# A change to a kernel

A Trainium2 kernel in Tile. Each change is traced through the code before it is run; then its result is given, and at the end why.

## The inputs

From the reference program:

~~~python
D_MODEL = 2048
BATCH = 1
SEQ = 256
DEPTH = 1
PLE_DIM = 256
D_FF = 5632
RET_HEADS = 8
RET_DK = 128
RET_DV = 256
RET_CHUNK = 128
RET_THETA = 10000.0
ATT_HEADS = 16
ATT_KV_HEADS = 4
ATT_DH = 64
WINDOW = 128
ATT_BLOCK = 128
ROPE_THETA = 500000.0
ROPE_DIMS = ATT_DH // 4
LN_EPS = 1e-5
GN_EPS = 1e-5
RET_QK = RET_HEADS * RET_DK
RET_V = RET_HEADS * RET_DV
ATT_Q = ATT_HEADS * ATT_DH
ATT_KV = ATT_KV_HEADS * ATT_DH
IN_SIZES = (RET_QK, RET_QK, RET_V, RET_V, ATT_Q, ATT_KV, ATT_KV, D_MODEL, D_MODEL)
D_IN = sum(IN_SIZES)
SPLIT_POINTS = tuple(int(v) for v in np.cumsum(IN_SIZES)[:-1])
kernel_name = "hybrid_retention_swa_sink_macaron_deepnorm"
_drawn_inputs = setup_inputs
def setup_inputs(seed: int = 0) -> dict:
    key = jax.random.key(seed)
    ks = jax.random.split(key, 20)
    f32 = jnp.float32
    beta = (8.0 * DEPTH) ** -0.25
    def nrm(k, shape, scale):
        return jax.random.normal(k, shape, f32) * scale
    x = jax.random.normal(ks[0], (BATCH, SEQ, D_MODEL), f32)
    p = jax.random.normal(ks[1], (DEPTH, BATCH, SEQ, PLE_DIM), f32)
    offset = jax.random.randint(ks[2], (BATCH, 1), 0, 4096, dtype=jnp.int32)
    positions = offset + jnp.arange(SEQ, dtype=jnp.int32)[None, :]
    ln_g = 1.0 + nrm(ks[3], (DEPTH, 4, D_MODEL), 0.02)
    ln_b = nrm(ks[4], (DEPTH, 4, D_MODEL), 0.02)
    w_ffn1_gu = nrm(ks[5], (DEPTH, D_MODEL, 2 * D_FF), D_MODEL ** -0.5)
    w_ffn1_down = nrm(ks[6], (DEPTH, D_FF, D_MODEL), beta * D_FF ** -0.5)
    w_in = nrm(ks[7], (DEPTH, D_MODEL, D_IN), D_MODEL ** -0.5)
    ret_gn_g = 1.0 + nrm(ks[8], (DEPTH, RET_V), 0.02)
    att_sinks = nrm(ks[9], (DEPTH, ATT_HEADS), 1.0)
    w_ret_out = nrm(ks[10], (DEPTH, RET_V, D_MODEL), RET_V ** -0.5)
    w_att_out = nrm(ks[11], (DEPTH, ATT_Q, D_MODEL), ATT_Q ** -0.5)
    w_mix_out = nrm(ks[12], (DEPTH, D_MODEL, D_MODEL), beta * D_MODEL ** -0.5)
    w_ffn2_gu = nrm(ks[13], (DEPTH, D_MODEL, 2 * D_FF), D_MODEL ** -0.5)
    w_ffn2_down = nrm(ks[14], (DEPTH, D_FF, D_MODEL), beta * D_FF ** -0.5)
    w_ple_gate = nrm(ks[15], (DEPTH, D_MODEL, D_MODEL), D_MODEL ** -0.5)
    w_ple_proj = nrm(ks[16], (DEPTH, PLE_DIM, D_MODEL), beta * PLE_DIM ** -0.5)
    return {"x": x, "p": p, "positions": positions, "ln_g": ln_g, "ln_b": ln_b,
            "w_ffn1_gu": w_ffn1_gu, "w_ffn1_down": w_ffn1_down, "w_in": w_in,
            "ret_gn_g": ret_gn_g, "att_sinks": att_sinks, "w_ret_out": w_ret_out,
            "w_att_out": w_att_out, "w_mix_out": w_mix_out, "w_ffn2_gu": w_ffn2_gu,
            "w_ffn2_down": w_ffn2_down, "w_ple_gate": w_ple_gate, "w_ple_proj": w_ple_proj}
def setup_inputs(seed=0):
    import zlib
    import numpy as np
    out = dict(_drawn_inputs(seed))
    spreads = {}
    factors = {}
    for name, (base, spread) in spreads.items():
        noise = np.random.default_rng([zlib.crc32(name.encode()), seed]).standard_normal(out[name].shape)
        drawn = base * np.exp(spread * noise) if base else spread * noise
        out[name] = __import__('jax').numpy.asarray(drawn.astype(out[name].dtype))
    for name, factor in factors.items():
        out[name] = (out[name] * factor).astype(out[name].dtype)
    return out
~~~

## The kernel

This version passes the check below. Parts that the changes do not touch are left out, as marked.

~~~python
from contextlib import ExitStack
import concourse.bass as bass
import concourse.tile as tile
from concourse import mybir
from concourse._compat import with_exitstack
from concourse.masks import make_identity
F32 = mybir.dt.float32
F32R = mybir.dt.float32r
I32 = mybir.dt.int32
AF = mybir.ActivationFunctionType
ALU = mybir.AluOpType
PSUM = bass.MemoryType.PSUM
P = 128
S = 256
D = 2048
FF = 5632
HR, DK, DV = 8, 128, 256
HA, HKV, DH = 16, 4, 64
WINDOW = 128
ALPHA = 2.0**0.25
LN_EPS = 1e-5
GN_EPS = 1e-5
KD = D // P
KF = FF // P
HELD_MIX, HELD_END = 6, 8
FRONT = 6
FRONT_PAIRS = 3
HELD_PAIRS = 3
SLOTS = 46
SEVEN = (0, 1, 2)
SEVEN_DOWN = (6, 7, 8, 9)
BIG = 3.0e38
MAGIC = 12582912.0
INV_2PI = 0.15915494309189535
TWO_PI = (6.283203125, -1.7814338207244873e-05, -3.4824552130885422e-09, 2.489120021209601e-13)
@with_exitstack
def layer(ctx: ExitStack, tc: tile.TileContext, io):
    nc = tc.nc
    sync, act, dve, pool, pe = nc.sync, nc.scalar, nc.vector, nc.gpsimd, nc.tensor
    const = ctx.enter_context(tc.tile_pool(name="const", bufs=1))
    big = ctx.enter_context(tc.tile_pool(name="big", bufs=1))
    slots = ctx.enter_context(tc.tile_pool(name="slots", bufs=SLOTS))
    small = ctx.enter_context(tc.tile_pool(name="small", bufs=3))
    dram = ctx.enter_context(tc.tile_pool(name="dram", bufs=1, space=bass.MemoryType.DRAM))
    psum = ctx.enter_context(tc.tile_pool(name="psum", bufs=8, space=PSUM))
    def bank(name):
        return psum.tile([P, 512], F32, tag="ps", name=name)
    def banks(name):
        return [bank(name + str(j)) for j in range(2)]
    def slot(shape, dt, name):
        return slots.tile(shape, dt, tag="slot", name=name)
    def half(name):
        return slot([P, 2, 256], F32, name)
    plan = []
    def chunk_of(key):
        name, at = key[0], key[1:]
        if name.endswith("_gu"):
            j, gu, c = at
            w = io[name][2 * j : 2 * j + 2, gu, c // 2, :, c % 2 * 2 : c % 2 * 2 + 2, :]
            return w.rearrange("g p k n -> p g (k n)")
        if name[-1] == "2":
            j, c = at
            w = io[name[:-1]][j : j + 2, c // 2, :, c % 2 * 2 : c % 2 * 2 + 2, :]
            return w.rearrange("g p k n -> p g (k n)")
        return io[name][at]
    def split(dst_hi, dst_lo, src, lo_engine=None):
        act.copy(dst_hi, src)
        (lo_engine or dve).tensor_tensor(dst_lo, src, dst_hi, ALU.subtract)
    class Chunk:
        def __init__(self, key, pieces=1, queue=None):
            src = chunk_of(key)
            self.key, self.paired = key, key[0].endswith("_gu") or key[0][-1] == "2"
            self.name = "_".join(map(str, key))
            self.raw = slot(list(src.shape), F32, "r" + self.name)
            n = src.shape[2] // pieces
            self.parts = [slice(j * n, j * n + n) for j in range(pieces)]
            for at in self.parts:
                (queue or sync).dma_start(self.raw[:, :, at], src[:, :, at])
        def make_hi(self):
            self.hi, self.lo = (slot(list(self.raw.shape), F32R, w + self.name) for w in "hl")
        def make_part(self, at):
            split(self.hi[:, :, at], self.lo[:, :, at], self.raw[:, :, at])
        def make(self):
            self.make_hi()
            split(self.hi, self.lo, self.raw)
        def of(self, v, kk):
            if self.paired:
                return v.rearrange("p g (k n) -> p g k n", k=2)[:, :, kk, :]
            return v[:, kk, :]
        def columns(self, kk):
            return self.of(self.hi, kk), self.of(self.lo, kk)
    class Single:
        loads, makes, keeps, time = 1, 2, 2, 12
        def __init__(self, key):
            self.key = key
        def load(self, **how):
            self.chunk = Chunk(self.key, **how)
        def make(self):
            self.chunk.make()
    class Seven:
        loads, makes, keeps, time = 3, 6, 7, 18
        def __init__(self, key, other):
            self.key, self.other = key, other
        def load(self):
            self.a = a = Chunk(self.key)
            src = chunk_of(self.other)
            self.u, self.b = (slot([P, 2, 512], F32, w + a.name) for w in "ux")
            def shaped(x):
                return x.rearrange("p (g n) -> p g n", g=2) if a.paired else x
            self.shaped = shaped
            (b11, _), (b12, b22) = (
                [a.of(x, e) for e in range(2)] for x in (chunk_of(self.key), src)
            )
            for e in range(2):
                sync.dma_start(shaped(self.u[:, e]), b12)
            sync.dma_start(shaped(self.b[:, 0]), b22)
            pool.dma_start(shaped(self.u[:, 0]), b11, accum_op=ALU.add)
            pool.dma_start(shaped(self.u[:, 1]), b22, accum_op=ALU.add)
        def make(self):
            a, u, shaped = self.a, self.u, self.shaped
            nm = a.name
            b11, b21 = a.of(a.raw, 0), a.of(a.raw, 1)
            v = slot([P, 2, 512], F32, "v" + nm)
            t3, t2, t4 = (shaped(x) for x in (u[:, 1], v[:, 0], v[:, 1]))
            dve.tensor_tensor(t2, b11, t3, ALU.add)
            dve.tensor_tensor(t4, t2, b21, ALU.add)
            def parted(name, x):
                hi, lo = (slot([P, 2, 512], F32R, w + name + nm) for w in "hl")
                split(hi, lo, x)
                return [(hi[:, e], lo[:, e]) for e in range(2)]
            a.make()
            self.b11, self.b21 = a.columns(0), a.columns(1)
            both = slot([P, 2, 512], F32R, "b" + nm)
            self.b22 = both[:, 0], both[:, 1]
            split(both[:, 0], both[:, 1], self.b[:, 0])
            self.t1, self.t3 = parted("u", u)
            self.t2, self.t4 = parted("v", v)
    loaded, ready = [], []
    room = {"slots": 0, "used": 0, "ahead": 45, "far": 90}
    def fill():
        while True:
            queued = sum(u.time for u in ready)
            left = room["slots"] - room["used"]
            if loaded and queued < room["ahead"] and loaded[0].makes <= left:
                u = loaded.pop(0)
                u.make()
                room["used"] += u.keeps - u.loads
                ready.append(u)
                continue
            first = loaded[0] if loaded else plan[0] if plan else None
            queued += sum(u.time for u in loaded)
            if plan and queued < room["far"] and plan[0].loads + first.makes <= left:
                u = plan.pop(0)
                u.load()
                room["used"] += u.loads
                loaded.append(u)
                continue
            return
    def take(key):
        if not ready:
            fill()
        u = ready.pop(0)
        assert u.key == key, (u.key, key)
        return u
    def done(u):
        room["used"] -= u.keeps
        fill()
    def slots_for_weights(n):
        room["slots"] = n
    side = []
    lazy = []
    idle = lambda: None
    def run_side(n=1):
        for _ in range(n):
            if side:
                side.pop(0)()
        if lazy and next(lazy[0], "end") == "end":
            lazy.pop(0)
    def features_chunk(key, n_k, rhs, ps):
        c, chunks = key[-1], n_k // 4
        u = take(key)
        hi, lo = u.chunk.hi, u.chunk.lo
        def high(kk):
            k = 4 * c + kk
            for f in range(2):
                pe.matmul(
                    ps[f], hi[:, kk, f * P : (f + 1) * P], rhs(k),
                    start=k == 0, stop=k == n_k - 1,
                )
        def low(kk):
            k = 4 * c + kk
            for f in range(2):
                pe.matmul(
                    ps[f][:, :S], lo[:, kk, f * P : (f + 1) * P], rhs(k)[:, :S],
                    start=False, stop=False,
                )
        for kk in range(3):
            high(kk)
        if c < chunks - 1:
            high(3)
            for kk in range(4):
                low(kk)
        else:
            for kk in range(4):
                low(kk)
            high(3)
        done(u)
        run_side()
    def features_out(groups, n_k, rhs, before=None):
        for c in range(n_k // 4):
            if before is not None:
                before(c)
            for key, ps in groups:
                features_chunk(key + (c,), n_k, rhs, ps)
    class Sum:
        def __init__(self, ap, n):
            self.ap, self.n, self.left = ap, n, n
        def add(self, left, right):
            (ah, al), (bh, bl) = left, right
            o = self.ap
            if len(bh.shape) == 3:
                o = o.rearrange("p (g n) -> p g n", g=2)
            first = self.left == self.n
            self.left -= 1
            pe.matmul(o, al, bh, start=first, stop=False)
            pe.matmul(o, ah, bh, start=False, stop=False)
            pe.matmul(o, ah, bl, start=False, stop=self.left == 0)
    def half_of(a, t):
        return tuple(x[:, t * P : (t + 1) * P] for x in a)
    def tokens_chunk(chunk, k0, lhs, sums, ts, kks=(0, 1)):
        for t in ts:
            for kk in kks:
                sums[t].add(half_of(lhs(k0 + kk), t), chunk.columns(kk))
    def tokens_out(key, n_k, lhs, ps, n=512, before=None):
        nk = 1024 // n
        sums = [Sum(ps[t][:, :n], n_k) for t in range(2)]
        for c in range(n_k // nk):
            u = take(key + (c,))
            tokens_chunk(u.chunk, c * nk, lhs, sums, (0, 1), range(nk))
            done(u)
            run_side()
    def block_units(units, keys):
        for kind, p in units:
            if kind == "P":
                plan.extend(Single(keys(n, p)) for n in range(2))
            else:
                plan.append(Seven(keys(0, p), keys(1, p)))
    def block(name, units, keys, lhs, forms, sums, fold, before=None):
        sevens = [p for kind, p in units if kind == "S"]
        if sevens:
            p1, p6, p7, q5 = (Sum(bank(f"{name}s{j}"), len(sevens)) for j in range(4))
        for j, (kind, p) in enumerate(units):
            if before is not None:
                before(j)
            if kind == "P":
                for n in range(2):
                    u = take(keys(n, p))
# ... lines 258 to 278 left out
    def seven_forms(full, hi, lo):
        a11, a21 = (full[:, 0::2, t * P : (t + 1) * P] for t in range(2))
        a12, a22 = (full[:, 1::2, t * P : (t + 1) * P] for t in range(2))
        raw = slot([P, 8, P], F32, "sums")
        f5, f6, f7, f3 = (raw[:, 2 * j : 2 * j + 2, :] for j in range(4))
        dve.tensor_tensor(f5, a21, a22, ALU.subtract)
        dve.tensor_tensor(f7, a11, a21, ALU.subtract)
        dve.tensor_tensor(f6, f5, a11, ALU.subtract)
        dve.tensor_tensor(f3, a12, f6, ALU.add)
        split(hi, lo, raw)
        return lambda e: [(hi[:, 2 * j + e, :], lo[:, 2 * j + e, :]) for j in range(4)]
    def seven_common(p1, p6, p7, q5):
        e, w = slot([P, 2, 512], F32, "eve"), slot([P, 2, 512], F32, "evw")
        act.copy(e[:, 0], p1)
        dve.tensor_tensor(w[:, 0], e[:, 0], p6, ALU.add)
        dve.tensor_tensor(e[:, 1], w[:, 0], p7, ALU.add)
        dve.tensor_tensor(w[:, 0], q5, w[:, 0], ALU.subtract)
        dve.tensor_tensor(w[:, 1], q5, e[:, 1], ALU.subtract)
        return e, w
    def plan_features(keys, n_k):
        for c in range(n_k // 4):
            for key in keys:
                plan.append(Single(key + (c,)))
    def plan_tokens(key, n_k, nk=2):
        for c in range(n_k // nk):
            plan.append(Single(key + (c,)))
    def paired_out(key, n_k, lhs, ps, before=None):
        sums = [Sum(ps[t], n_k) for t in range(2)]
        for c in range(n_k // 2):
            if before is not None and c % 2 == 0:
                before(c // 2)
            u = take(key + (c,))
            tokens_chunk(u.chunk, 2 * c, lhs, sums, (0, 1))
            done(u)
            run_side()
# ... lines 314 to 329 left out
    def rsqrt(dst, var, n, eps):
        v = small.tile([P, 2, n], F32, tag=f"nv{n}", name="nv")
# ... lines 332 to 335 left out
        s = small.tile([P, n], I32, tag=f"ns{n}", name="ns")
        dve.tensor_scalar(s, v[:, 0].bitcast(I32), 1, None, ALU.logical_shift_right)
        y = small.tile([P, n], I32, tag=f"ny{n}", name="ny")
        dve.tensor_scalar(y, s, -1.0, float(0x5F3759DF - 2**31), ALU.mult, ALU.add)
        def square(cur, w, name):
            b = small.tile([P, n], F32, tag=f"nb{n}", name=name)
            if n == 1:
                dve.tensor_scalar(b, cur, cur, w, ALU.mult, ALU.mult)
            else:
                dve.tensor_tensor(b, cur, cur, ALU.mult)
                dve.tensor_tensor(b, b, w, ALU.mult)
            return b
        y0 = y.bitcast(F32)
        h = square(y0, v[:, 0], "nh")
        q = small.tile([P, n], F32, tag=f"nq{n}", name="nq")
        dve.scalar_tensor_tensor(q, h, 10.0 / 3.0, h, ALU.subtract, ALU.mult)
        y1 = small.tile([P, n], F32, tag=f"nc{n}", name="ncur")
        dve.scalar_tensor_tensor(y1, q, 5.0, y0, ALU.add, ALU.mult)
        b = square(y1, v[:, 1], "nb")
        dve.scalar_tensor_tensor(dst, b, 3.0, y1, ALU.subtract, ALU.mult)
    def ln_vectors(i):
        out = []
        for name in ("ln_g", "ln_b"):
            for hf in range(2):
                v = slot([P, 1024], F32, f"{name}{i}_{hf}")
                sync.dma_start(
                    v, io[name][0, i : i + 1, hf * 1024 : (hf + 1) * 1024].broadcast_to([P, 1024])
                )
                out.append(v)
        return out[:2], out[2:]
    def ln_stats(stats, i, t, eps):
        mv = small.tile([P, 2], F32, tag="mv", name=f"mv{i}{t}")
        dve.bn_aggr(mv, stats.rearrange("p a b -> p (a b)"))
        rstd = small.tile([P, 1], F32, tag="rstd", name=f"rstd{i}{t}")
        rsqrt(rstd, mv[:, 1:2], 1, eps)
        return mv, rstd
    def ln_normal(y, t, mv, rstd, g, b, k0, nk):
        x = y[k0 // 4][:, t, k0 % 4 * P : (k0 % 4 + nk) * P]
        at = slice(k0 % 8 * P, (k0 % 8 + nk) * P)
        dve.scalar_tensor_tensor(x, x, mv[:, 0:1], g[k0 // 8][:, at], ALU.subtract, ALU.mult)
        dve.scalar_tensor_tensor(x, x, rstd, b[k0 // 8][:, at], ALU.mult, ALU.add)
    def ln_turn(y, t, i, new, k0, nk, keep=None):
        ps = bank(f"lnps{i}{t}{k0}").rearrange("p (a b) -> p a b", a=4)[:, :nk]
        for j in range(nk):
            k = k0 + j
            pe.transpose(ps[:, j, :], y[k // 4][:, t, k % 4 * P : (k % 4 + 1) * P], ident)
        if keep is not None:
            full = keep[:, k0 % 4 : k0 % 4 + nk, t * P : (t + 1) * P]
            act.copy(full, ps)
            ps = full
        dst = new[:, k0 : k0 + nk, :]
        split(dst[:, :, t * P : (t + 1) * P], dst[:, :, S + t * P : S + (t + 1) * P], ps)
    class Norm:
        def __init__(self, cols, sums, combine, y, stats, i, eps, keepers=(), away=None):
            self.cols, self.sums, self.combine, self.y, self.stats = cols, sums, combine, y, stats
            self.i, self.eps, self.away = i, eps, away
            self.keep = {g: slot([P, 4, S], F32, f"keep{i}{g}") for g in keepers}
            self.mvr = {}
        def columns(self, t, n):
            sl = self.y[self.cols[n]][:, t]
            self.combine(sl, self.sums[t][n].ap)
            dve.bn_stats(self.stats[:, t, self.cols[n], :], sl)
        def normal(self, t):
            self.columns(t, len(self.cols) - 1)
            self.mvr[t] = ln_stats(self.stats[:, t], self.i, t, self.eps)
            for k0 in (0, 2):
                ln_normal(self.y, t, *self.mvr[t], *self.vectors, k0, 2)
        def more(self, t, c):
            ln_normal(self.y, t, *self.mvr[t], *self.vectors, 4 * c, 4)
        def turn(self, t, c):
            args = self.y, t, self.i, self.new
            if c < 3:
                self.more(t, c + 1)
            if c == 0:
                for k0 in (0, 2):
                    ln_turn(*args, k0, 2, self.keep.get(c))
            else:
                ln_turn(*args, 4 * c, 4, self.keep.get(c))
        def run(self, steps, lhs, turns):
            self.vectors = ln_vectors(self.i)
            if self.i < 2:
                raw, pt = slot([P, 2, S], F32, "praw"), slot([P, 2, 512], F32R, "pt")
                sync.dma_start(raw, io["pT"])
                split(pt[:, :, :S], pt[:, :, S:], raw)
                p_parts.append(pt)
            self.new = big.tile([P, KD, 512], F32R, tag="ht", name=f"ht{self.i}")
            per = len(steps) // len(self.cols)
            def of_columns(t, j):
                if (j + 1) % per == 0 and j + 1 < len(steps):
                    self.columns(t, j // per)
            def between(n):
                for c, when in enumerate(turns):
                    if n == when:
                        self.turn(0, c)
            held_out(steps, lhs, self.sums, of_columns, lambda: self.normal(0), between)
            self.normal(1)
        def put_away(self):
            if self.away is not None:
                for c in range(4):
                    sync.dma_start(self.away[c], self.y[c])
        def first(self, steps, lhs, sums, turns):
            def hook(n):
                for c, when in enumerate(turns):
                    if n == when:
                        self.turn(1, c)
            kept = []
            for j, (key, k0, n) in enumerate(steps):
                u = take(key)
                kept.append(u)
                tokens_chunk(u.chunk, k0, lhs, [sums[t][n] for t in range(2)], (0,))
                fill()
                hook(j + 1)
            for j, (key, k0, n) in enumerate(steps):
                tokens_chunk(kept[j].chunk, k0, lhs, [sums[t][n] for t in range(2)], (1,))
                done(kept[j])
                hook(len(steps) + j + 1)
            self.put_away()
    def block_stats(stats, y, col):
        for t in range(2):
            dve.bn_stats(stats[:, t, col, :], y[col][:, t])
    def load_columns(src, col, name):
        v = slot([P, 2, 512], F32, f"{name}{col}")
        sync.dma_start(v, src[col])
        return v
    pp = {}
    p_parts = []
    def put_by(blks):
        pt = p_parts.pop()
        lhs = lambda k: (pt[:, k, :S], pt[:, k, S:])
        done_blks = []
        for blk in blks:
            u = take(("w_pp", blk, 0))
            ps = banks(f"pp{blk}")
            tokens_chunk(u.chunk, 0, lhs, [Sum(b, 2) for b in ps], (0, 1))
            done(u)
            done_blks.append((blk, ps))
        for blk, ps in done_blks:
            v = slot([P, 2, 512], F32, f"pps{blk}")
            for t in range(2):
                act.copy(v[:, t], ps[t])
            pp[blk] = dram.tile([P, 2, 512], F32, name=f"ppd{blk}")
            sync.dma_start(pp[blk], v)
    ident = const.tile([P, P], F32, name="ident")
    make_identity(nc, ident)
    cst = const.tile([P, 6], F32, name="cst")
    newton = cst[:, 4:6]
    mask = const.tile([P, 384], F32, name="mask")
    gn = const.tile([P, KD], F32, name="gn")
    sink = const.tile([P, HA], F32, name="sink")
    trig = []
    ht = big.tile([P, KD, 512], F32R, tag="ht", name="xt")
    def load_constants():
        act.dma_start(cst, io["cst"])
        act.dma_start(mask, io["mask"])
        act.dma_start(gn, io["gn"])
        act.dma_start(sink, io["att_sinks"].broadcast_to([P, HA]))
    x_columns = [
        io["x"][0, :, c * 512 : (c + 1) * 512].rearrange("(t p) n -> p t n", t=2) for c in range(4)
    ]
    rows = {i: [dram.tile([P, 2, 512], F32, name=f"y{i}{c}") for c in range(4)] for i in range(2)}
    def rotary_tables():
        pos_i = slot([P, S], I32, "pos_i")
        act.dma_start(pos_i, io["positions"].broadcast_to([P, S]))
        pos = slot([P, S], F32, "pos")
        yield
        dve.tensor_copy(pos, pos_i)
        table = slot([P, 4, S], F32, "trig")
        trig.extend(table[:, j, :] for j in range(4))
        cos_r, sin_r, cos_a, sin_a = trig
        for inv, sgn, cos, sin, nm in ((0, 2, cos_r, sin_r, "r"), (1, 3, cos_a, sin_a, "a")):
            w = slot([P, 4, S], F32, "rot" + nm)
            ang, n, na, nb = (w[:, j, :] for j in range(4))
            dve.tensor_scalar(ang, pos, cst[:, inv : inv + 1], None, ALU.mult)
            dve.tensor_scalar(n, ang, INV_2PI, MAGIC, ALU.mult, ALU.add)
            dve.tensor_scalar(n, n, MAGIC, None, ALU.subtract)
            dve.tensor_scalar(na, n, 1.0 / 2048.0, MAGIC, ALU.mult, ALU.add)
            dve.tensor_scalar(na, na, MAGIC, 2048.0, ALU.subtract, ALU.mult)
            dve.tensor_tensor(nb, n, na, ALU.subtract)
            yield
            for who, j in ((na, 0), (nb, 0), (na, 1), (nb, 1), (na, 2), (nb, 2), (na, 3)):
                dve.scalar_tensor_tensor(ang, who, -TWO_PI[j], ang, ALU.mult, ALU.add)
                if who is nb:
                    yield
            yield
            dve.tensor_scalar(n, ang, 3.1415925, -3.1415925, ALU.min, ALU.max)
            yield
            act.activation(nb, n, AF.Sin)
            yield
            dve.tensor_scalar(sin, nb, cst[:, sgn : sgn + 1], None, ALU.mult)
            dve.tensor_scalar(na, ang, 1.5707963267948966, None, ALU.add)
            dve.tensor_scalar(n, na, 3.141592653589793, -6.283185307179586, ALU.is_gt, ALU.mult)
            dve.tensor_tensor(na, na, n, ALU.add)
            dve.tensor_scalar(na, na, 3.1415925, -3.1415925, ALU.min, ALU.max)
            yield
            act.activation(cos, na, AF.Sin)
            yield
    def gu_units(j):
        if j == 0:
            return [("P", p) for p in range(KD // 2)]
        plain = [("P", p) for p in range(KD // 2) if p not in SEVEN]
        out = plain[: len(plain) - len(SEVEN)]
        for a, p in zip(SEVEN, plain[len(plain) - len(SEVEN) :]):
            out += [("S", a), p]
        return out
    def gu_keys(name, j):
        return lambda n, p: (name + "_gu", j, n, p)
    def down_units():
        first = []
        for g in range(KF // 4):
            first += [("S" if g in SEVEN_DOWN else "P", 2 * g), ("P", 2 * g + 1)]
        plain = [p for p in range(KF // 2) if p // 2 not in SEVEN_DOWN]
        second = [("P", p) for p in plain[:2]]
        rest = plain[2:]
        for g in SEVEN_DOWN:
            for e in range(2):
                second += [("S", 2 * g + e), ("P", rest.pop(0))]
        return first, second + [("P", p) for p in rest[:-HELD_PAIRS]], rest[-HELD_PAIRS:]
    def down_keys(name, b):
        return lambda n, p: (name + "_down", 2 * b + n, p)
    def plan_ffn(name):
        for j in range(KF // 4):
            block_units(gu_units(j), gu_keys(name, j))
        first, second, held = down_units()
        block_units(first, down_keys(name, 0))
        block_units(second, down_keys(name, 1))
        plan.extend(Single(down_keys(name, 1)(n, p)) for n in range(2) for p in held)
    def ffn(name, i, ht, norm, keep, residual, keepers, away):
        slots_for_weights(6 if i == 0 else 24)
        rhs = lambda k: (ht[:, k, :S], ht[:, k, S:])
        raws = []
        made = {}
        def forms(p):
            return made[p // 2](p % 2)
        def turned(j, v):
            raw = slot([P, 4, S], F32, f"{name}a{j}")
            raws.append(raw)
            ps = banks(f"{name}t{j}")
            for k in range(4):
                for t in range(2):
                    at = slice(k % 2 * S + t * P, k % 2 * S + t * P + P)
                    pe.transpose(ps[k // 2][:, at], v[:, t, k * P : (k + 1) * P], ident)
            for h in range(2):
                act.copy(raw[:, 2 * h : 2 * h + 2], ps[h].rearrange("p (b n) -> p b n", b=2))
        acts = {}
        def convert(g):
            hi, lo = (slot([P, 4, S], F32R, f"{name}a{w}{g}") for w in "hl")
            split(hi, lo, raws[g])
            acts[g] = hi, lo
        for j in range(KF // 4):
            pg, pu = banks(f"{name}g{j}"), banks(f"{name}u{j}")
            units = gu_units(j)
            plain = len(units) - sum(kind == "S" for kind, p in units)
            n_of = {(0, 0): KD, (0, 1): KD, (1, 0): KD, (1, 1): KD}
            for kind, p in units:
                if kind == "S":
                    for at in ((0, 0), (0, 1), (1, 0)):
                        n_of[at] -= 1
                    n_of[1, 1] -= 2
            sums = [[Sum((pg, pu)[n][t], n_of[t, n]) for n in range(2)] for t in range(2)]
            got = []
            if norm is not None and j == 0:
                front, units = units[:FRONT_PAIRS], units[FRONT_PAIRS:]
                steps = [(gu_keys(name, 0)(n, p), 2 * p, n) for _, p in front for n in range(2)]
                norm.first(steps, rhs, sums, (2, 3, 4, 6))
            def before(u, j=j, offset=KD // 2 - len(units)):
                u += offset
                if j == 0 and norm is None and u % 2 == 0:
                    first_chunk(u // 2)
                    if u == 6:
                        slots_for_weights(24)
                    if u == 2:
                        load_constants()
                        lazy.append(rotary_tables())
                if j == 0 and u == 7:
                    for g in sorted({p // 2 for p in SEVEN}):
                        hi, lo = (slot([P, 8, P], F32R, f"{name}f{w}{g}") for w in "hl")
                        made[g] = seven_forms(keep[g], hi, lo)
                if j == KF // 4 - 1 and u in (4, 6):
                    convert(u // 2 - 2)
            block(f"{name}{j}", units, gu_keys(name, j), rhs, forms, sums, lambda *a: got.extend(seven_common(*a)), before)
            if got:
                g, v = got
                for x, ps in ((g, pg), (v, pu)):
                    for t in range(2):
                        dve.tensor_tensor(x[:, t], x[:, t], ps[t], ALU.add)
                act.activation(g, g, AF.Silu)
                dve.tensor_tensor(v, g, v, ALU.mult)
            else:
                v = slot([P, 2, 512], F32, f"{name}v{j}")
                for t in range(2):
                    act.activation(v[:, t], pg[t], AF.Silu)
                for t in range(2):
                    dve.tensor_tensor(v[:, t], v[:, t], pu[t], ALU.mult)
            later(2, lambda j=j, v=v: turned(j, v))
        stats = small.tile([P, 2, 4, 6], F32, tag="stats", name=name + "st", bufs=1)
        def others(n):
            slots_for_weights(SLOTS - 4 - n)
        lhs = lambda k: tuple(a[:, k % 4, :] for a in acts[k // 4])
        y = {}
        space = big.tile([P, 2 * len(SEVEN_DOWN), 8, P], F32R, tag="ht", name=name + "forms")
        made = {}
        first, second, held = down_units()
        n_of = {}
        for b, units in enumerate((first, second + [("P", p) for p in held])):
            s = sum(kind == "S" for kind, p in units)
            n_of[b] = {(t, n): KF - (2 * s if t and n else s) for t in range(2) for n in range(2)}
        def fold(b):
            def f(*a):
                e, w = seven_common(*a)
                for x, v in ((y[2 * b], e), (y[2 * b + 1], w)):
                    dve.scalar_tensor_tensor(x, x, 2.0 * ALPHA, v, ALU.mult, ALU.add)
            return f
        def before_unit(u):
            g = u // 2 + 2
            others(2 * KF // 4 - max(0, KF // 4 - 1 - g) + (2 if u >= 10 else 0))
            if u % 2 == 0:
                if 2 <= u < 2 + 2 * len(SEVEN_DOWN):
                    at = u // 2 - 1
                    made[SEVEN_DOWN[at]] = seven_forms(raws[SEVEN_DOWN[at]], space[:, 2 * at], space[:, 2 * at + 1])
                if g < KF // 4:
                    convert(g)
            if u in (11, 12):
                y[u - 11] = load_columns(residual, u - 11, name + "y")
        pn = [banks(f"{name}d{n}") for n in range(2)]
        sums = [[Sum(pn[n][t], n_of[0][t, n]) for n in range(2)] for t in range(2)]
        block(f"{name}d0", first, down_keys(name, 0), lhs, forms, sums, fold(0), before_unit)
        for n in range(2):
            for t in range(2):
                dve.tensor_tensor(y[n][:, t], y[n][:, t], pn[n][t], ALU.add)
        for n in range(2):
            block_stats(stats, y, n)
        last = {}
        for at, (kind, p) in enumerate(second + [("P", p) for p in held]):
            last[p // 2] = at
        def before_unit(u):
            others(4 + 2 * sum(at >= u for at in last.values()))
            if u in (12, 13):
                y[u - 10] = load_columns(residual, u - 10, name + "y")
        pt_ = [banks(f"{name}e{t}") for t in range(2)]
        sums = [[Sum(pt_[t][n], n_of[1][t, n]) for n in range(2)] for t in range(2)]
        block(f"{name}d1", second, down_keys(name, 1), lhs, forms, sums, fold(1), before_unit)
        slots_for_weights(24)
        steps = [(down_keys(name, 1)(n, p), 2 * p, n) for n in range(2) for p in held]
        def combine(sl, p):
            dve.tensor_tensor(sl, sl, p, ALU.add)
        norm = Norm((2, 3), sums, combine, y, stats, i, 4 * LN_EPS, keepers, away)
        norm.run(steps, lhs, (8, 9, 11, 12))
        return norm
    def joined(ps, name, dst=None):
        lo = half(name + "lo")
        v = half(name + "v") if dst is None else dst
        for f in range(2):
            act.copy(lo[:, f], ps[f][:, S:])
            dve.tensor_tensor(v[:, f], ps[f][:, :S], lo[:, f], ALU.add)
        return v
    def rotate(ps, name, dst, cos, sin, shuffle):
        q = joined(ps, name)
        qs = half(name + "sh")
        dve.stream_shuffle(qs, q, shuffle)
        c, s = (v[:, None, :].broadcast_to([P, 2, S]) for v in (cos, sin))
        pool.tensor_tensor(q, q, c, ALU.mult)
        pool.tensor_tensor(qs, qs, s, ALU.mult)
        pool.tensor_tensor(dst, q, qs, ALU.add)
    SH_R = [(i + 16) % 32 for i in range(32)]
    SH_A = [i + 8 if i < 8 else i - 8 if i < 16 else i for i in range(32)]
    def plan_mixers():
        plan_tokens(("w_rv", 0), KD)
        for grp in range(8):
            plan_features([("w_in_f", grp)], KD)
        for blk in range(1, 4):
            plan_tokens(("w_rv", blk), KD)
        for grp in range(8, 16, 2):
            plan_tokens(("w_in_f2", grp), KD)
        for grp in range(16, 21):
            plan_features([("w_in_f", grp)], KD)
        plan_tokens(("w_av",), KD, nk=4)
        for grp in range(21, 37, 2):
            plan_tokens(("w_in_f2", grp), KD)
        for j in range(0, 8, 2):
            plan_tokens(("w_ret2", j), KD)
            plan_tokens(("w_att2", j), KD // 2)
        for blk in range(4):
            plan_tokens(("w_mix", blk), KD)
    def later(n, job):
        for j in range(n):
            if len(side) <= j:
                side.append(idle)
        side.insert(n, job)
    def mixers(ht, norm, residual, keepers, away):
        slots_for_weights(24)
        cos_r, sin_r, cos_a, sin_a = trig
        rhs = lambda k: (ht[:, k, :S], ht[:, k, S:])
        both_halves = lambda k: ht[:, k, :]
        rq = [slot([P, 4, S], F32, f"rq{j}") for j in range(2)]
        rk = [slot([P, 4, S], F32, f"rk{j}") for j in range(2)]
        def rotated(grp, ps):
            who = (rq, rk)[grp // 4][grp % 4 // 2]
            rotate(ps, f"rr{grp}", who[:, grp % 2 * 2 : grp % 2 * 2 + 2, :], cos_r, sin_r, SH_R)
        rv = []
        def values(blk, ps):
            v = slot([P, 2, 512], F32, f"rvs{blk}")
            act.copy(v[:, 0], ps[0])
            dve.tensor_copy(v[:, 1], ps[1])
            rv.append(v)
        ps = banks("rv0")
# ... lines 741 to 763 left out
        def ret1(h):
            def f():
                q, k = rq[h // 4][:, h % 4, :], rk[h // 4][:, h % 4, :]
                ps = bank(f"rs{h}").rearrange("p (a b) -> p a b", a=2)
                pe.matmul(ps[:, 0, :S], k[:, :P], q, start=True, stop=True)
                pe.matmul(ps[:, 1, :P], k[:, P:], q[:, P:], start=True, stop=True)
                s = slot([P, 384], F32, f"rsc{h}")
                d = decay[h // 2][:, h % 2, :]
                dve.tensor_tensor(s[:, :S], ps[:, 0, :S], d[:, :S], ALU.mult)
                dve.tensor_tensor(s[:, S:], ps[:, 1, :P], d[:, S:], ALU.mult)
                keep["s", h] = s
            return f
        def ret2(h):
            def f():
                s = keep.pop(("s", h))
                v = rv[h // 2][:, :, h % 2 * DV : h % 2 * DV + DV]
                ps = bank(f"ro{h}").rearrange("p (a b) -> p a b", a=2)
# ... lines 781 to 783 left out
                st = small.tile([P, 2, 6], F32, tag="gst", name=f"gst{h}")
                mv = small.tile([P, 2, 2], F32, tag="gmv", name=f"gmv{h}")
# ... lines 786 to 790 left out
        def ret2b(h):
            def f():
                ps, mv = keep.pop(("m", h))
                rs = small.tile([P, 2], F32, tag="grs", name=f"grs{h}")
                rsqrt(rs, mv[:, :, 1], 2, GN_EPS)
                o = half(f"ron{h}")
                for t in range(2):
                    dve.tensor_scalar(
                        o[:, t], ps[:, t, :DV], mv[:, t, 0:1], rs[:, t : t + 1], ALU.subtract, ALU.mult
                    )
                keep["o", h] = o
            return f
        def ret2c(h):
            def f():
                o = keep["o", h]
                pool.tensor_tensor(o, o, gate_v[h], ALU.mult)
            return f
        def ret3(h):
            def f():
                o = keep.pop(("o", h))
                ps = bank(f"rt{h}").rearrange("p (a b) -> p a b", a=2)
                for e in range(2):
                    for t in range(2):
                        pe.transpose(ps[:, e, t * P : (t + 1) * P], o[:, t, e * P : (e + 1) * P], ident)
                keep["r", h] = ps
            return f
        def ret3b(h):
            def f():
                ps = keep.pop(("r", h))
                ret_t[h] = slot([P, 2, 512], F32R, f"rett{h}")
                for e in range(2):
                    gk = gn[:, 2 * h + e : 2 * h + e + 1]
                    hi, lo = ret_t[h][:, e, :S], ret_t[h][:, e, S:]
                    act.mul(hi, ps[:, e, :S], gk)
                    dve.scalar_tensor_tensor(lo, ps[:, e, :S], gk, hi, ALU.mult, ALU.subtract)
            return f
# ... lines 827 to 853 left out
        for j in range(5):
            ps = banks(f"aqk{j}")
            features_out([(("w_in_f", grp), ps)], KD, both_halves)
            grp += 1
            dst = akv[:, 0:2, :] if j == 4 else aq[j // 2][:, j % 2 * 2 : j % 2 * 2 + 2, :]
            rotate(ps, f"ra{j}", dst, cos_a, sin_a, SH_A)
        ps = banks("av")
        tokens_out(("w_av",), KD, rhs, ps, n=256)
        for t in range(2):
            dve.tensor_copy(akv[:, 2 + t, :], ps[t][:, :S])
        assert not side or len(side) < 3
        run_side(len(side))
        att_t = []
        def att1(m):
            def f():
# ... lines 869 to 876 left out
                mx = small.tile([P, 2, 2], F32, tag="amx", name=f"amx{m}")
# ... lines 878 to 884 left out
                nm = small.tile([P, 2, 2], F32, tag="anm", name=f"anm{m}")
                dve.tensor_scalar(nm, mx, -1.0, None, ALU.mult)
                es = small.tile([P, 2, 2], F32, tag="aes", name=f"aes{m}")
# ... lines 888 to 890 left out
        def att1b(m):
            def f():
                s, nm, es = keep["a", m]
                act.activation(es, es, AF.Exp)
                sm = small.tile([P, 2, 2], F32, tag="asm", name=f"asm{m}")
                for t in range(2):
                    for e in range(2):
                        x = s[:, e, :P] if t == 0 else s[:, e, P:]
                        act.activation(
                            x, x, AF.Exp, bias=nm[:, t, e : e + 1], accum_out=sm[:, t, e : e + 1]
                        )
                keep["b", m] = sm
            return f
        def att1c(m):
            def f():
                (s, nm, es), sm = keep.pop(("a", m)), keep.pop(("b", m))
                dve.tensor_tensor(sm, sm, es, ALU.add)
                dve.reciprocal(sm, sm)
                for t in range(2):
                    for e in range(2):
                        x = s[:, e, :P] if t == 0 else s[:, e, P:]
                        dve.tensor_scalar(x, x, sm[:, t, e : e + 1], None, ALU.mult)
                keep["p", m] = s
            return f
        def att2(m):
            def f():
                s = keep.pop(("p", m))
                ps = banks(f"at{m}")
                for e in range(2):
                    for j in range(3):
                        pe.transpose(ps[e][:, j * P : (j + 1) * P], s[:, e, j * P : (j + 1) * P], ident)
                pt = slot([P, 2, 384], F32, f"apt{m}")
                for e in range(2):
                    act.copy(pt[:, e], ps[e][:, :384])
                keep["pt", m] = pt
            return f
        def att3(m):
            def f():
                pt = keep.pop(("pt", m))
                c = m // 4
                ps = banks(f"ao{m}")
# ... lines 932 to 945 left out
        for m in range(8):
            side.append(att1(m))
            side.append(att1b(m))
            side.append(att3(m - 1) if m else idle)
            side.append(att1c(m))
            side.append(idle)
# ... lines 952 to 955 left out
        for j in range(8):
# ... lines 957 to 960 left out
            for t in range(2):
                act.copy(sig[-1][:, t], ps[t])
        run_side(len(side))
        mix_t = []
        y = {}
        def of_pairs(v, k):
            a = v[k // 2][:, k % 2, :]
            return a[:, :S], a[:, S:]
        def turned(v, kk):
            mt = slot([P, 2, 512], F32R, f"mixt{len(mix_t)}")
            mix_t.append(mt)
            ps = bank(f"mxt{len(mix_t)}").rearrange("p (a b) -> p a b", a=2)
            for j in range(2):
                for t in range(2):
                    pe.transpose(ps[:, j, t * P : (t + 1) * P], v[:, t, (kk + j) * P : (kk + j + 1) * P], ident)
            split(mt[:, :, :S], mt[:, :, S:], ps)
# ... lines 977 to 990 left out
        stats = small.tile([P, 2, 4, 6], F32, tag="stats", name="mixst", bufs=1)
        def combine(sl, p):
            dve.scalar_tensor_tensor(sl, sl, ALPHA, p, ALU.mult, ALU.add)
# ... lines 994 to 1003 left out
        ps = banks("mo3")
# ... lines 1005 to 1016 left out
    def embedding(ht, norm, y):
        slots_for_weights(24)
        stats = small.tile([P, 2, 4, 6], F32, tag="stats", name="plst", bufs=1)
        def finish(blk, ps, sg, t):
            sl = y[blk][:, t]
            act.activation(sg[:, t], ps, AF.Sigmoid)
            dve.tensor_tensor(sg[:, t], sg[:, t], pp[blk][:, t], ALU.mult)
            dve.scalar_tensor_tensor(sl, sl, ALPHA, sg[:, t], ALU.mult, ALU.add)
            dve.bn_stats(stats[:, t, blk, :], sl)
        def last_norm(t, mv, rstd):
            rows = io["out"][0, t * P : (t + 1) * P]
            for c in range(4):
                ln_normal(y, t, mv, rstd, g, b, 4 * c, 4)
                at = slice(c * 512, c * 512 + 512)
                (act if t and c % 2 else sync).dma_start(rows[:, at], y[c][:, t])
        lhs = lambda k: (ht[:, k, :S], ht[:, k, S:])
        for blk in range(4):
# ... lines 1034 to 1058 left out
            def first_done():
                finish(3, pgs[0], sg, 0)
                last_norm(0, *ln_stats(stats[:, 0], 3, 0, LN_EPS))
# ... lines 1062 to 1065 left out
    def first_chunk(c):
        if c == 0:
            load_x_chunk(0)
            fill()
        if c < 3:
            load_x_chunk(c + 1)
    x_parts = {}
    def load_x_chunk(c):
        raw = slot([P, 4, S], F32, f"xraw{c}")
        x_parts[c] = raw
        pieces = 4 if c == 0 else 1
        parts = [slice(j * 4 // pieces, (j + 1) * 4 // pieces) for j in range(pieces)]
        for at in parts:
            sync.dma_start(raw[:, at], io["xT"][c][:, at])
        if c == 0:
            u = plan.pop(0)
            u.load(pieces=2, queue=act)
            u.chunk.make_hi()
            room["used"] += u.keeps
            ready.append(u)
        for j, at in enumerate(parts):
# ... lines 1087 to 1090 left out
    with tc.manual_schedule():
        warm = small.tile([P, 1], F32, tag="nc1", name="warm")
# ... lines 1093 to 1099 left out
        for blk in range(4):
            plan_tokens(("w_pg", blk), KD)
        kept = sorted({p // 2 for p in SEVEN})
        norm = ffn("f1", 0, ht, None, x_parts, x_columns, (), rows[0])
        put_by((0, 1))
# ... lines 1105 to 1109 left out
def kernel(**inputs):
# ... lines 1111 to 1115 left out
    def by_columns(w, n_k):
        k, n = w.shape
        return put(w.reshape(k // 512, 4, 128, n // 256, 256).transpose(3, 0, 2, 1, 4))
    def by_tokens(w, n=512):
        k, cols = w.shape
        nk = 1024 // n
        return put(w.reshape(k // (128 * nk), nk, 128, cols // n, n).transpose(3, 0, 2, 1, 4))
    def gu(w):
        return put(
            w.reshape(4, 4, 128, 2, FF // 256, 256).transpose(4, 3, 0, 2, 1, 5)
        )
# ... lines 1127 to 1131 left out
    half_of = lane % 32 // 16
    order = lane // 32 * 16 + lane % 16 + 64 * half_of
    rq, rk = (w.reshape(D, HR, DK)[:, :, order].reshape(D, HR * DK) for w in (rq, rk))
    heads = np.array([[8 * c + i, 8 * c + 4 + i] for c in range(2) for i in range(4)]).ravel()
    aq = aq.reshape(D, HA, DH)[:, heads].reshape(D, HA * DH)
    w_att = a["w_att_out"][0].reshape(HA, DH, D)[heads].reshape(HA * DH, D)
    f32 = np.float32
    def inverse_frequencies(theta, half):
        e = (np.arange(half, dtype=f32) / f32(half)).astype(np.float64)
        return f32(1) / np.power(np.float64(f32(theta)), e).astype(f32)
# ... lines 1142 to 1185 left out
    io = {
        k[3:]: nc.dram_tensor(k, v.shape, mybir.dt.from_np(v.dtype), kind="ExternalInput").ap()
        for k, v in arrays.items()
    }
    io["out"] = nc.dram_tensor("out_h", (1, S, D), F32, kind="ExternalOutput").ap()
# ... lines 1191 to 1195 left out
~~~

## The check

Each version is built for the chip and then run in the instruction-level simulator with its race detector on. The run must end, and the outputs must be finite and agree with the reference within bounds. A version can fail by a data race, a semaphore race, a deadlock, NaN or inf, wrong values, a read of memory that it has not written, or a refusal by the build. The simulator fills memory that was never written with NaN and refuses most reads of bytes that still belong to an earlier tile. Tile gives a tile its slot at its first write; tiles of one tag take their slots in the order in which the code first writes them, while other ready work may be reordered; a deadlock over slots is found when the kernel is built.

## Change 1, to the kernel above

~~~diff
--- before.py
+++ after.py
@@ -27,7 +27,7 @@
 FRONT_PAIRS = 3
 HELD_PAIRS = 3
 SLOTS = 46
-SEVEN = (0, 1, 2)
+SEVEN = (0, 1, 2, 3)
 SEVEN_DOWN = (6, 7, 8, 9)
 BIG = 3.0e38
 MAGIC = 12582912.0
~~~

### Trace

1. The diff has one hunk: `SEVEN` goes from (0, 1, 2) to (0, 1, 2, 3). It feeds `gu_units`, the plan, `n_of`, `made`, `kept`, and through the unit order the tag "ps" (8 banks) and the tag "slot" (46). `SEVEN_DOWN` is untouched.

2. Unit lists. `KD // 2` is 8. For j == 0 the list stays eight "P" units. For j from 1 to 10, `plain` was p = 3..7, so `plain[:2]` led: P3 P4, then S0 P5 S1 P6 S2 P7. Now `plain` is p = 4..7 and `out = plain[: 4 - 4]` is empty. The list becomes S0 P4 S1 P5 S2 P6 S3 P7. The plan and the loop both call `gu_units`, so the `take` keys agree.

3. Does p = 3 have forms? `made[p // 2](p % 2)` gives `made[1](1)`. `{p // 2 for p in SEVEN}` is {0, 1} before and after, so both groups are built at j == 0, u == 7, and `kept` is unchanged. `hi[:, 2 * j + e, :]` with e = 1 reaches index 7 of 8. This is in bounds and written.

4. Do the counts close? With four sevens, `n_of` is 12 for (0,0), (0,1) and (1,0), and 8 for (1,1). Four P units give 8 adds to each sum, and four S units give one more to each of three sums: 12, 12, 12, 8. The common sums get `len(sevens)` = 4. The start and stop flags would fall correctly, if the partly omitted `block` adds as `n_of` declares.

5. Slots of tag "slot": the form tiles still number four (hi and lo for two groups). A Seven loads 3, makes 6 and keeps 7, and `fill` admits it only where `loaded[0].makes <= left`, under 24. No two S units become adjacent: P7 of one j precedes S0 of the next. No overrun appears here.

6. PSUM banks. `banks(f"{name}g{j}")` and `banks(f"{name}u{j}")` give 4 tiles, and `p1, p6, p7, q5` give 4 more: 8 tiles of `bufs=8`. The common four live from the first S unit until `fold`, where `seven_common` reads them. The pg and pu banks live until the adds after `block`. A slot is taken at first write, so the position of the first S unit matters.

7. Who else wants a bank inside the block? `later(2, lambda j=j, v=v: turned(j, v))` pads `side` to [idle, idle, job], so the job runs at the third `run_side` pop. `turned` calls `banks(f"{name}t{j}")`, which is 2 banks, and writes them with `pe.transpose`.

8. Old order, j = 1: P3 and P4 are four Singles. With one pop per Single, as in `tokens_out` and `paired_out`, `turned(0)` falls after the third. Live banks are then 4 + 2 = 6. Its `act.copy` calls free the two before or as S0 takes the common four: 4 + 4 = 8. That fits.

9. New order, j = 1: S0 comes first and writes the common four, plus three of pg and pu. P4 opens the (1,1) bank. The third pop comes around P4 or soon after, with all 8 banks open: 4 common with three S units outstanding, 4 direct with further adds outstanding. `turned(0)` then needs a ninth and a tenth bank.

10. Could the transposes slip past? Under `tc.manual_schedule()` and one PE instruction stream, the later adds to these sums follow the transposes. The transposes wait for a bank that is released only after `seven_common` or the pg/pu adds, and those need the later matmuls. That is a cycle. `turned(0)` is first written before the next block's banks, yet one of the block's 8 must be released first.

11. Could the job run before S0's first write? The S branch of `block` lies partly in omitted lines, so its number of pops is unseen. Three pops ahead of its first matmul would be needed. If S pops once at its end, the job lands after P4; if it pops two or three times at its end, it lands within P4 or after S0. After S0, 7 banks are open and one is free, so `turned`'s second bank still fails once its own pair is needed for `k // 2` = 1.

12. Other places: j = 2..10 repeat the same pattern. The job of j = 10 falls in the down block, whose first twelve units are P, with room. `convert` at u 4 and 6 finds `raws[0]` and `raws[1]`. Nothing further breaks.

13. Weighing: counts, forms and SBUF slots close. The bank demand of 10 against 8 at j = 1 of the first FFN is met on every schedule that the printed lines allow, and a slot deadlock is found at build. The forecast is a deadlock; the remaining doubt lies in the hidden S branch.

Verdict before the run: it deadlocks (chance of passing: 8 in 100).

### Result

The version deadlocked.

~~~text
DeadlockException: Deadlock detected!
Tile f1t00_645 (needed by I-647, InstMatmult from kernel.py::576) is waiting for a slot of tag 'ps' of pool 'psum' (bufs=8); all of that tag's slots are held by f11s0_552, f11s1_553, f11s2_554, f11s3_555, f1g10_548, f1g11_549, f1u10_550, f1u11_551.
If the tiles on a line above must be live at the same time, raise bufs= for their tag or give some of them another tag.
  line 1191, in kernel: with tile.TileContext(nc) as tc:
~~~

## Trying a fix

Steps 9 and 10 found it: f1t00, a bank of `turned(0)`, finds f11s0 to f11s3, f1g10, f1g11, f1u10 and f1u11 in all 8 slots of 'ps'. Emptying `plain[: 4 - 4]` put S0 ahead; P4 must precede it, with the job by P4's likely second pop.

~~~diff
--- before.py
+++ after.py
@@ -536,5 +536,5 @@
         out = plain[: len(plain) - len(SEVEN)]
         for a, p in zip(SEVEN, plain[len(plain) - len(SEVEN) :]):
-            out += [("S", a), p]
+            out += [p, ("S", a)]
         return out
     def gu_keys(name, j):
@@ -627,5 +627,5 @@
                 for t in range(2):
                     dve.tensor_tensor(v[:, t], v[:, t], pu[t], ALU.mult)
-            later(2, lambda j=j, v=v: turned(j, v))
+            later(1, lambda j=j, v=v: turned(j, v))
         stats = small.tile([P, 2, 4, 6], F32, tag="stats", name=name + "st", bufs=1)
         def others(n):
~~~

The order becomes P4 S0 P5 S1 P6 S2 P7 S3, and `later(1, ...)` puts the job at the second pop, likely after P4's second Single. Then 4 direct banks and 2 of `turned` are live, and their copies precede S0's need of 4. All four sevens and the add counts stay, and no two S units adjoin. The risks are an S unit at a block's end, hidden lines of `block`, and numerical bounds under a fourth seven. Chance of passing: 77 in 100.

The patched version passed the check.

The run confirms that the reordered list and the earlier job together remove the cycle with all four Sevens kept; it was not run on a chip. This cures the fault. Neither hunk was tested alone, and the pop count per unit rests on left-out lines of `block`. Given up is one pop between the activations and `turned`, also in the last block. All blocks from j = 1, in both FFNs, use the mended lines; the print shows no other place to mend.

## Why change 1 failed

The rule is that of `bufs=8`: a deferred job may ask for banks only while the sums then open leave room, or can be released without matmuls that the code writes after the job. It comes from PE's single stream, kept in written order by `tc.manual_schedule()`, and from the waits for slots of one tag. Before the change, P3 and P4, four Singles, stood ahead of S0, so the job met only the four direct banks. The patch cures the cycle without adding a bank or stepping round a check.

On a chip. The build stops while the instructions are being ordered, so no program exists and nothing reaches a chip.

The trace in hindsight. The forecast was right, and step 9 decided it. The counts hold on recount: sums of 12, 12, 12 and 8 in step 4, form groups {0, 1} in step 3, twelve leading P units in step 12. Steps 8, 9 and 11 rested on left-out lines of `block` for the number of pops per unit. The result settles that doubt as far as needed: `f1u11` was already held, so by the counts in `n_of` the job came after P4 had opened that bank, not directly after S0. What step 11 says of a job directly after S0, and with it the "every schedule" of step 13, does not follow: the copy of `ps[0]` needs only the transposes of k = 0 and 1, so it could free the one open slot for `ps[1]`. The run did not meet that case. The pass of the patched version with four Sevens supports steps 3 to 5.

To carry over. When a change reorders units that open long-lived PSUM accumulators, find the unit at which each deferred side job pops and add its banks to the sums then open, against `bufs` of the shared tag. A total above `bufs` is a deadlock only where the slots that the job waits for cannot be released without work that must follow the job.
